# A change to a kernel

A Trainium2 kernel in Tile. Each change is traced through the code before it is run; then its result is given, and at the end why.

## The inputs

From the reference program:

~~~python
D_MODEL = 1024
BATCH = 1
SEQ = 256
DEPTH = 1
N_HEADS = 8
N_KV_HEADS = 2
HEAD_DIM = 64
WINDOW = 128
BLOCK = 128
ATTN_Q = N_HEADS * HEAD_DIM
ATTN_KV = N_KV_HEADS * HEAD_DIM
N_BUCKETS = 32
MAX_EXACT = N_BUCKETS // 2
MAX_DISTANCE = 128
GM_WIDTH = 512
GM_GROUPS = 4
GM_GROUP_DIM = GM_WIDTH // GM_GROUPS
GM_CHUNK = 128
IN_WIDTH = ATTN_Q + 2 * ATTN_KV + 2 * GM_WIDTH + 2 * D_MODEL
N_GROUPS = 4
EXPERTS_PER_GROUP = 8
N_EXPERTS = N_GROUPS * EXPERTS_PER_GROUP
TOP_K = 2
D_EXPERT = 512
MOE_BLOCK = 128
EPS = 1e-6
NEG = -1e30
DEPTH_2 = 2
CHUNK = 64
CONV_CH = 512
CONV_WIDTH = 3
GLA_HEADS = 4
GLA_DK = 64
GLA_DV = 128
GLA_KW = GLA_HEADS * GLA_DK
GLA_VW = GLA_HEADS * GLA_DV
GATE_RANK = 16
GATE_NORMALIZER = 16.0
GATE_LOG_MIN = -1.0
MIX_WIDTH = CONV_CH + GLA_VW
IN_WIDTH_2 = 3 * CONV_CH + 2 * GLA_KW + 2 * GLA_VW + GATE_RANK
D_FF = 2816
N_EXPERTS_2 = 8
D_FF_EXPERT = 2816
N_DENSE = (DEPTH_2 + 1) // 2
N_MOE = DEPTH_2 // 2
LN_EPS = 1e-5
RMS_EPS = 1e-6
def setup_inputs(seed=0):
    out = dict(first_inputs(seed))
    for name, value in second_inputs(seed + 1).items():
        if name != "x":
            out[name + "_2"] = value
    return out
def setup_inputs(seed=0):
    import zlib
    import numpy as np
    out = dict(_drawn_inputs(seed))
    spreads = {}
    factors = {'sinks': 4.456,
     'gm_ln_g': 3.038,
     'gm_ln_b': 2.764,
     'b_router_g': 8.0,
     'b_router_e': 3.885,
     'gk_b_2': 7.548,
     'gla_norm_w_2': 5.591}
    for name, (base, spread) in spreads.items():
        noise = np.random.default_rng([zlib.crc32(name.encode()), seed]).standard_normal(out[name].shape)
        drawn = base * np.exp(spread * noise) if base else spread * noise
        out[name] = jnp.asarray(drawn.astype(out[name].dtype))
    for name, factor in factors.items():
        out[name] = (out[name] * factor).astype(out[name].dtype)
    return out
~~~

## The kernel

This version passes the check below. Parts that the changes do not touch are left out, as marked.

~~~python
from contextlib import ExitStack
import numpy as np
import concourse.bass as bass
import concourse.tile as tile
from concourse import mybir
F32 = mybir.dt.float32
F32R = mybir.dt.float32r
BF16 = mybir.dt.bfloat16
I32 = mybir.dt.int32
U32 = mybir.dt.uint32
PSUM = bass.MemoryType.PSUM
DRAM = bass.MemoryType.DRAM
AF = mybir.ActivationFunctionType
OP = mybir.AluOpType
AX = mybir.AxisListType
P = 128
SEQ = 256
D = 1024
KD = D // P
NEG = -1e30
BIG = 3e38
# ... lines 22 to 30 left out
BUCKETS = [1, 2, 3, 4, 5, 6, 7, 8, 9, 10, 11, 12, 13, 14, 15, 16,
# ... lines 32 to 36 left out
def const_table():
# ... lines 38 to 45 left out
    lo = np.array([-BIG] + BUCKETS, np.float32) - 1
    hi = np.array(BUCKETS + [BIG], np.float32) - 1
# ... lines 48 to 50 left out
class Build:
    def __init__(self, tc, es, ins, out, dbg=None):
        self.tc, self.nc, self.I, self.out, self.dbg = tc, tc.nc, ins, out, dbg
        self.es = es
        self.const = es.enter_context(tc.tile_pool(name="const", bufs=1))
        self.ringp = es.enter_context(tc.tile_pool(name="ring", bufs=RING))
        self.splitp = es.enter_context(tc.tile_pool(name="split", bufs=AHEAD + 1))
        self.psum = es.enter_context(tc.tile_pool(name="psum", bufs=4, space=PSUM))
        self.dram = es.enter_context(tc.tile_pool(name="scratch", bufs=1, space=DRAM))
        self.small = es.enter_context(tc.tile_pool(name="small", bufs=2))
# ... lines 61 to 63 left out
        self.tiles = {}
        self.order = []
        self.last = {}
        self.live = {}
# ... lines 68 to 71 left out
        self.tiles[key] = parts
# ... lines 73 to 92 left out
    def run(self):
# ... lines 94 to 98 left out
        for i, (run, key, split) in enumerate(self.jobs):
            if split is not None:
                n = todo.index(i)
                while nxt < len(todo) and nxt <= n + AHEAD:
# ... lines 103 to 109 left out
                    hi = self.splitp.tile([P, 1024], F32R, name="wh", tag="wh")
                    lo = self.splitp.tile([P, 1024], F32R, name="wl", tag="wl")
# ... lines 112 to 125 left out
                hi, lo = parts.pop(i)
# ... lines 127 to 133 left out
    def ps(self, tag="mm", name=None):
        return self.psum.tile([P, 512], F32, name=name or tag, tag=tag)
# ... lines 136 to 140 left out
    def t(self, shape, name, dt=F32, bufs=None, tag=None):
        kw = {} if bufs is None else {"bufs": bufs}
        return self.pp.tile(shape, dt, name=name, tag=tag or name, **kw)
    def sm(self, shape, name, dt=F32):
        return self.small.tile(shape, dt, name=name, tag=name)
# ... lines 146 to 152 left out
    def mm(self, out, lhsT, rhs, start, stop):
        self.nc.tensor.matmul(out, lhsT=lhsT, rhs=rhs, start=start, stop=stop)
# ... lines 155 to 158 left out
    def split(self, hi, lo, x):
        nc = self.nc
        nc.scalar.activation(hi, x, AF.Copy)
        nc.vector.tensor_sub(lo, x, hi.bitcast(F32))
    def stats(self, x, eps, rms):
        nc = self.nc
        n = x.shape[1] // 512
        st = self.sm([P, n, 6], "bn_st")
        for i in range(n):
            nc.vector.bn_stats(st[:, i, :], x[:, i * 512:(i + 1) * 512])
        mv = self.sm([P, 2], "bn_mv")
        nc.vector.bn_aggr(mv, st.rearrange("p a b -> p (a b)"))
        r = self.sm([P, 1], "bn_r")
        if rms:
            nc.vector.scalar_tensor_tensor(out=r, in0=mv[:, 0:1], scalar=mv[:, 0:1], in1=mv[:, 1:2],
                                           op0=OP.mult, op1=OP.add)
# ... lines 175 to 180 left out
    def normed(self, out, x, eps, rms):
# ... lines 182 to 185 left out
        else:
            nc.vector.tensor_scalar(out=out, in0=x, scalar1=mu, scalar2=r, op0=OP.subtract, op1=OP.mult)
    def transposed(self, xn, hi, lo, A, B):
        nc = self.nc
        for jj in range(0, KD, 2):
# ... lines 191 to 195 left out
            if hi is not None:
                tmp = self.sm([P, 512], "sv").rearrange("p (a s) -> p a s", a=2)
            else:
                tmp = lo[:, jj:jj + 2, :]
            for a in range(2):
                j = jj + a
                src, dst = ps[:, a * 256:(a + 1) * 256], tmp[:, a, :]
                if a == 0:
                    nc.vector.tensor_scalar(out=dst, in0=src, scalar1=A[:, j:j + 1], scalar2=B[:, j:j + 1],
                                            op0=OP.mult, op1=OP.add)
                else:
                    nc.scalar.activation(dst, src, AF.Identity, scale=A[:, j:j + 1], bias=B[:, j:j + 1])
            if hi is not None:
                self.split(hi[:, jj:jj + 2, :], lo[:, jj:jj + 2, :], tmp)
# ... lines 210 to 214 left out
    def setup(self):
        nc, I = self.nc, self.I
# ... lines 217 to 250 left out
        self.csr = self.const.tile([P, 16, 32], F32, name="csr")
        self.ones = self.const.tile([P, P], F32, name="ones")
        nc.gpsimd.memset(self.ones, 1.0)
# ... lines 254 to 262 left out
        nc, I = self.nc, self.I
# ... lines 264 to 269 left out
    def setup2(self):
        nc = self.nc
        ps = self.ps()
        self.transpose(ps[:, 0:16], self.cc)
        cs = self.sm([P, 16], "cs")
        nc.scalar.activation(cs, ps[:, 0:16], AF.Silu)
        nc.vector.tensor_copy(self.csr, cs.unsqueeze(2).to_broadcast([P, 16, 32]))
    def setup3(self):
        ps = self.ps()
        self.transpose(ps[:, 0:P], self.vec_raw)
        self.nc.vector.tensor_copy(self.vt, ps[:, 0:P])
    def col(self, name, n):
        c = self.vcol[name]
        return self.vt[:, c:c + n]
    def ada_bias(self, i, c):
# ... lines 285 to 291 stand in the diff
            key = ("ada", i, c)
            self.weight(key, [(lambda t: t.rearrange("p (j n) -> p j n", j=KD),
                               w[:, c * 512:(c + 1) * 512].rearrange("(j p) n -> p j n", p=P))])
            def run(t, c=c):
                if c % 6 == 0:
                    self.ada_bias(i, c)
# ... lines 298 to 307 stand in the diff
                                               op0=OP.add, op1=OP.add)
                if c in (4, 5, 10, 11):
                    dst = self.grow[0 if c < 10 else 1]
                    for g in range(4):
                        o = (c % 2) * 512 + g * P
                        nc.gpsimd.partition_broadcast(dst[:, o:o + P], s[32 * g:32 * g + 1, :])
                else:
                    self.transpose(ps[:, P:2 * P], s)
                    nc.vector.tensor_copy(self.mod[i][:, c * 4:c * 4 + 4], ps[:, P:2 * P:32])
            self.job(run, key)
    def scale_shift(self, i, which, g, b=None):
# ... lines 319 to 321 left out
        A = self.sm([P, 8], "ss_a")
        nc.vector.tensor_mul(A, sc, g)
        if b is None:
            return A, sh
        B = self.sm([P, 8], "ss_b")
# ... lines 327 to 341 stand in the diff
            nc.scalar.dma_start(posq[32 * g:32 * g + 32, :, :], src.partition_broadcast(32))
        nc.gpsimd.memset(rb, 0.0)
# ... lines 344 to 365 stand in the diff
            for g in range(4):
                p0, q0 = 32 * i + 8 * g, 32 * g + 8 * i
                nc.scalar.dma_start(d1[q0:q0 + 8].rearrange("q h s -> h q s"),
                                    res[0][p0:p0 + 8].rearrange("h k (r s) -> h (k r) s", r=2))
                nc.scalar.dma_start(d0[q0:q0 + 8].rearrange("q h s -> h q s"),
                                    res[1][p0:p0 + 8].rearrange("h k (r s) -> h (k r) s", r=4))
        self.rel_d = (d0, d1)
    def first_block(self):
        nc, I, J = self.nc, self.I, self.job
# ... lines 375 to 394 left out
        def qjob(i):
            def split(t):
                return view(t, 0).rearrange("p j (two h d) -> p j two h d", two=2, d=64)[:, :, :, i, :]
            def run(wh, wl):
# ... lines 399 to 402 left out
                nc.scalar.activation(self.qT[:, i, :], ps[:, 0:SEQ], AF.Copy)
            J(run, ("win", 0), split)
        def gvjob(c, n0, dst0):
            box = {}
            for half in range(2):
                def split(t, half=half):
                    return view(t, c)[:, 4 * half:4 * half + 4, n0:n0 + 256]
                def run(wh, wl, half=half):
                    if half == 0:
                        box["ps"] = [self.ps(), self.ps()]
                    for jj in range(4):
                        j = half * 4 + jj
# ... lines 415 to 418 left out
                    if half == 1:
# ... lines 420 to 423 left out
        def begin():
            self.new_phase("blk1")
            self.setup()
            self.x = [self.const.tile([P, D], F32, name=f"x{t}") for t in range(2)]
# ... lines 428 to 444 stand in the diff
            A, B = self.scale_shift(0, 1, self.col("norm1_g", 8))
            self.transposed(self.xn, self.hh, self.hl, A, B)
            self.qT = self.t([P, 4, SEQ], "qT")
# ... lines 448 to 452 left out
            self.sga = self.t([P, 8, SEQ], "sga")
            self.sgb = self.t([P, 8, SEQ], "sgb")
            self.s1 = self.t([P, 8, 256], "s1")
            self.s0 = self.t([P, 8, 128], "s0")
            nc.gpsimd.dma_start(self.s1, self.rel_d[1])
            nc.gpsimd.dma_start(self.s0, self.rel_d[0])
            nc.gpsimd.affine_select(out=self.s1, in_=self.s1, pattern=[[0, 8], [-1, 256]], compare_op=OP.is_ge,
                                    fill=NEG, base=P, channel_multiplier=1)
            nc.gpsimd.affine_select(out=self.s1, in_=self.s1, pattern=[[0, 8], [1, 256]], compare_op=OP.is_gt,
                                    fill=NEG, base=0, channel_multiplier=-1)
            nc.gpsimd.affine_select(out=self.s0, in_=self.s0, pattern=[[0, 8], [-1, P]], compare_op=OP.is_ge,
                                    fill=NEG, base=0, channel_multiplier=1)
            self.sink = self.sm([P, 8], "sink")
# ... lines 466 to 468 left out
        wjob(1, 0, lambda ps: nc.scalar.activation(self.kT, ps, AF.Copy))
        wjob(1, 1, lambda ps: nc.scalar.activation(self.vT, ps, AF.Copy))
        for i in range(4):
            qjob(i)
        def scores1():
            for a in range(2):
                ps = [self.ps(), self.ps()]
                for i in range(2):
                    for kv in range(2):
                        r = slice(64 * kv, 64 * kv + 64)
                        self.mm(ps[kv][:, i * 256:(i + 1) * 256], self.qT[r, 2 * a + i, P:2 * P], self.kT[r, :],
                                True, True)
                for kv in range(2):
                    s = self.s1[:, kv * 4 + 2 * a:kv * 4 + 2 * a + 2, :]
                    nc.vector.scalar_tensor_tensor(out=s, in0=ps[kv].rearrange("p (a b) -> p a b", a=2), scalar=0.125,
                                                   in1=s, op0=OP.mult, op1=OP.add)
            for t in range(2):
                ps = self.ps()
                self.transpose(ps[:, 0:P], self.vT[:, t * P:(t + 1) * P])
                nc.scalar.activation(self.v[:, t, :], ps[:, 0:P], AF.Copy)
        def scores0():
            for kv in range(2):
                ps = self.ps()
                r = slice(64 * kv, 64 * kv + 64)
                for i in range(4):
                    self.mm(ps[:, i * P:(i + 1) * P], self.qT[r, i, 0:P], self.kT[r, 0:P], True, True)
                s = self.s0[:, kv * 4:kv * 4 + 4, :]
                nc.vector.scalar_tensor_tensor(out=s, in0=ps.rearrange("p (a b) -> p a b", a=4), scalar=0.125,
                                               in1=s, op0=OP.mult, op1=OP.add)
        def softmax(s, n):
            m = self.sm([P, 8], "sm_m")
            nc.vector.tensor_reduce(out=m, in_=s, axis=AX.X, op=OP.max)
            nc.vector.tensor_tensor(out=m, in0=m, in1=self.sink, op=OP.max)
            nc.vector.tensor_tensor(out=s, in0=s, in1=m.unsqueeze(2).to_broadcast([P, 8, n]), op=OP.subtract)
            nc.scalar.activation(s, s, AF.Exp)
            e = self.sm([P, 8], "sm_e")
            nc.vector.tensor_sub(e, self.sink, m)
            nc.scalar.activation(e, e, AF.Exp)
            d = self.sm([P, 8], "sm_d")
            nc.vector.tensor_reduce(out=d, in_=s, axis=AX.X, op=OP.add)
            nc.vector.tensor_add(d, d, e)
            nc.vector.reciprocal(d, d)
            nc.vector.tensor_tensor(out=s, in0=s, in1=d.unsqueeze(2).to_broadcast([P, 8, n]), op=OP.mult)
        def attend(blk):
            s, nt = (self.s1, 2) if blk else (self.s0, 1)
# ... lines 514 to 526 left out
            nc.vector.tensor_copy(self.ya[:, :, blk * P:(blk + 1) * P], ps.rearrange("p (a b) -> p a b", a=4))
# ... lines 528 to 534 left out
        def gm_w():
# ... lines 536 to 538 left out
            tril = self.cst[:, K_TRIL:K_TRIL + P].unsqueeze(1).to_broadcast([P, 4, P])
            nc.vector.tensor_tensor(out=self.gm[:, 2, :].rearrange("p (g t) -> p g t", g=4),
                                    in0=ps.rearrange("p (g t) -> p g t", g=4), in1=tril, op=OP.mult)
# ... lines 542 to 547 left out
        def gm_mix():
            for t in range(2):
# ... lines 550 to 553 left out
                sv = self.sm([P, 512], "sv")
                nc.vector.tensor_add(sv, ps, self.gm[:, 3, :])
                u = self.gu[:, :, t * P:(t + 1) * P]
                nc.vector.tensor_tensor(out=u, in0=u, in1=sv.rearrange("p (g t) -> p g t", g=4), op=OP.mult)
            self.dump("yb", self.gu)
        def gate_evac(dst, m):
            return lambda ps: nc.scalar.activation(dst()[:, m, :], ps, AF.Sigmoid)
        def gelu_evac(m):
            return lambda ps: nc.scalar.activation(self.gu[:, m, :], ps, AF.Gelu_apprx_tanh)
# ... lines 563 to 585 stand in the diff
            wjob(4, m, gate_evac(lambda: self.sga, 2 + m))
        def ya():
# ... lines 588 to 594 stand in the diff
        def ya_split():
            self.dump("ya", self.ya)
            ya = self.t([P, 2, 4, SEQ], "yas", F32R, tag="s1")
            self.yah, self.yal = ya[:, 0], ya[:, 1]
            self.split(self.yah, self.yal, self.ya)
            self.ybh = self.t([P, 4, SEQ], "ybh", F32R, tag="xn1")
            self.ybl = self.t([P, 4, SEQ], "ybl", F32R, tag="s0")
            self.split(self.ybh, self.ybl, self.gu)
# ... lines 603 to 615 stand in the diff
        self.weight("pb", [(lambda t: t.rearrange("p (i n) -> p i n", i=4),
                            I["p_b"][0].rearrange("(i p) n -> p i n", p=P))])
        def merge_job(key, q):
            def split(t):
                return t.rearrange("p (i n) -> p i n", i=4)[:, :, q * 256:(q + 1) * 256]
            def run(wh, wl):
# ... lines 622 to 629 left out
                if key == "pa":
                    nc.vector.tensor_mul(self.sga[:, sl, :], self.sga[:, sl, :], ps)
                else:
                    nc.vector.tensor_mul(self.sgb[:, sl, :], self.sgb[:, sl, :], ps)
                    nc.vector.tensor_add(self.sga[:, sl, :], self.sga[:, sl, :], self.sgb[:, sl, :])
                    self.split(self.mh[:, sl, :], self.ml[:, sl, :], self.sga[:, sl, :])
# ... lines 636 to 644 left out
        def out_jobs(key, w, lhs, kt, evac):
            for c in range(kt // 4):
# ... lines 647 to 649 left out
                for i in range(4):
# ... lines 651 to 653 left out
                    def run(wh, wl, kk=kk):
                        if kk == 0:
                            self.acc = [self.ps("acc") for _ in range(4)]
                        xh, xl = lhs()
                        for t in range(2):
                            for h in range(2):
                                sl = slice(h * 512, (h + 1) * 512)
                                self.mm3(self.acc[t * 2 + h], xh[:, kk, t * P:(t + 1) * P], xl[:, kk, t * P:(t + 1) * P],
# ... lines 662 to 666 left out
        def x1():
            for t in range(2):
                for h in range(2):
                    sl = slice(h * 512, (h + 1) * 512)
                    y = self.sm([P, 512], "sv")
# ... lines 672 to 679 stand in the diff
        for j in range(KD):
            self.mm(ps[0:n, 0:SEQ], wr[:, j, :], hT[:, j, :], j == 0, j == KD - 1)
        lt = self.t([n, SEQ], "lg_t")
        nc.vector.tensor_copy(lt, ps[0:n, 0:SEQ])
        L = self.t([P, 2, n], "lg")
        ps = self.ps()
        for t in range(2):
            self.transpose(ps[:, t * n:(t + 1) * n], lt[:, t * P:(t + 1) * P])
# ... lines 688 to 690 left out
        else:
            nc.vector.tensor_tensor(out=L, in0=src, in1=bias.unsqueeze(1).to_broadcast([P, 2, n]), op=OP.add)
# ... lines 693 to 702 left out
    def dispatch(self, tops, n, scale):
# ... lines 704 to 710 left out
        for t in range(2):
# ... lines 712 to 721 left out
            nc.vector.tensor_scalar(out=w1, in0=io, scalar1=f[:, 0:1], scalar2=e[:, 1:2], op0=OP.is_equal, op1=OP.mult)
            nc.vector.tensor_scalar(out=W[:, t, :], in0=io, scalar1=f[:, 1:2], scalar2=e[:, 2:3],
                                    op0=OP.is_equal, op1=OP.mult)
            nc.vector.tensor_add(W[:, t, :], W[:, t, :], w1)
            nc.vector.tensor_scalar(out=M[:, t, :], in0=io, scalar1=f[:, 0:1], scalar2=None, op0=OP.is_equal)
            nc.vector.scalar_tensor_tensor(out=M[:, t, :], in0=io, scalar=f[:, 1:2], in1=M[:, t, :],
                                           op0=OP.is_equal, op1=OP.add)
        nc.vector.tensor_copy(Mb, M)
        ps = self.ps()
# ... lines 731 to 735 left out
        nc.vector.tensor_scalar(out=M, in0=M, scalar1=-1e6, scalar2=1e6, op0=OP.mult, op1=OP.add)
        nc.vector.tensor_tensor(out=rk, in0=M, in1=ps[:, 0:2 * n].rearrange("p (t n) -> p t n", t=2), op=OP.add)
        nc.vector.tensor_copy(cnt, ps[:, 2 * n:3 * n])
        return W, rk, cnt
    def overflow(self, n, cap, body):
        nc, tc = self.nc, self.tc
        ci = self.t([P, n], f"ov_c{n}", I32)
        mx = self.t([P, 1], f"ov_m{n}")
        mi = self.t([P, 1], f"ov_i{n}", I32)
# ... lines 745 to 748 left out
        with tc.If(most > cap):
            with tc.For_i(0, n, 1) as e:
                count = nc.values_load(ci[0:1, bass.ds(e, 1)], min_val=0, max_val=SEQ)
                with tc.If(count > cap):
                    rk = self.t([P, 2], f"ov_r{n}")
                    w = self.t([P, 2], f"ov_w{n}")
                    nc.vector.tensor_copy(rk.unsqueeze(2), self.rk[:, :, bass.ds(e, 1)])
                    nc.vector.tensor_copy(w.unsqueeze(2), self.W[:, :, bass.ds(e, 1)])
                    body(e, rk, w)
    def ov_gather(self, rk, w, base, Pt, hi, lo, X, PT, ws):
        nc = self.nc
        for t in range(2):
            nc.vector.tensor_scalar(out=Pt[t], in0=self.iota, scalar1=float(base), scalar2=rk[:, t:t + 1], op0=OP.add,
                                    op1=OP.is_equal)
        ps = self.ps()
# ... lines 764 to 769 left out
        for j in range(KD):
            ps = self.ps()
            for t in range(2):
                sl = slice(j * P, (j + 1) * P)
                self.mm(ps[:, 0:P], hi[t][:, sl].bitcast(F32), Pt[t], t == 0, False)
                self.mm(ps[:, 0:P], lo[t][:, sl].bitcast(F32), Pt[t], False, t == 1)
            nc.vector.tensor_scalar(out=X[:, j, :], in0=ps[:, 0:P], scalar1=self.mA[:, j:j + 1],
                                    scalar2=self.mB[:, j:j + 1], op0=OP.mult, op1=OP.add)
# ... lines 778 to 781 left out
        ps = self.ps()
# ... lines 783 to 785 left out
    def first_moe(self):
        nc, I, J = self.nc, self.I, self.job
        def begin():
# ... lines 789 to 807 left out
            for t in range(2):
# ... lines 809 to 813 left out
                nc.vector.tensor_reduce(out=p, in_=z[:, 0:4], axis=AX.X, op=OP.add)
# ... lines 815 to 819 left out
                nc.vector.scalar_tensor_tensor(out=le, in0=le, scalar=BIG, in1=L[:, t, 4:36], op0=OP.mult, op1=OP.add)
# ... lines 821 to 823 left out
        def slots(Pm, rk, e0, ne, c, base, dup):
            for t in range(2):
# ... lines 826 to 828 left out
                if dup:
                    io = io.unsqueeze(1).unsqueeze(1).to_broadcast([P, ne, 2, c])
                    r = r.unsqueeze(2).unsqueeze(2).to_broadcast([P, ne, 2, c])
# ... lines 832 to 835 left out
        self.slots = slots
# ... lines 837 to 913 left out
        J(lambda: setattr(self, "acc", [self.ps("acc") for _ in range(4)]))
        for e in range(NE1):
# ... lines 916 to 921 left out
            def proj(t, e=e, a=0, box=box):
# ... lines 923 to 926 left out
                w3 = t.rearrange("p (j n) -> p j n", j=KD)
# ... lines 928 to 960 left out
            def down(t, e=e, box=box):
                w3 = t.rearrange("p (i n) -> p i n", i=4)
# ... lines 963 to 989 left out
    def norm_in(self, l, which, rms, g, b, hi, lo, f32=None, xn=None):
# ... lines 991 to 1002 left out
    def gain(self, xn, g, b):
# ... lines 1004 to 1006 left out
        if b is not None:
            rb = self.t([P, D], "row_b")
            self.bcast_row(rb, b)
        for t in range(2):
            nc.gpsimd.tensor_mul(self.x[t], xn[t], rg)
            if b is not None:
                nc.gpsimd.tensor_add(self.x[t], self.x[t], rb)
    def residual(self, acc, grow):
        nc = self.nc
        for t in range(2):
            for h in range(2):
                sl = slice(h * 512, (h + 1) * 512)
                y = self.sm([P, 512], "sv")
                nc.vector.tensor_mul(y, acc(t, h), grow[:, sl])
                nc.vector.scalar_tensor_tensor(out=self.x[t][:, sl], in0=self.x[t][:, sl], scalar=ALPHA, in1=y,
                                               op0=OP.mult, op1=OP.add)
    def mixer(self, l):
        nc, I, J = self.nc, self.I, self.job
        w = I["w_in_2"][l]
        def begin():
# ... lines 1027 to 1029 left out
            if l == 0:
                g, b = ("final_g", I["final_g"].unsqueeze(0)), None
# ... lines 1032 to 1055 left out
        def vjobs():
            box = {}
            for q in range(4):
                def split(t, q=q):
                    return t.rearrange("p (j n) -> p j n", j=KD)[:, 2 * q:2 * q + 2, :]
                def run(wh, wl, q=q):
                    if q == 0:
                        box["ps"] = [self.ps(), self.ps()]
# ... lines 1064 to 1068 left out
                    if q == 3:
                        self.v2 = self.t([P, 2, 512], "v2", tag="xn0")
                        for t in range(2):
                            nc.scalar.activation(self.v2[:, t, :], box["ps"][t], AF.Copy)
# ... lines 1073 to 1076 left out
        def gate():
# ... lines 1078 to 1088 left out
            nc.vector.tensor_scalar(out=t1, in0=t1, scalar1=1.0 / 16.0, scalar2=-1.0, op0=OP.mult, op1=OP.max)
# ... lines 1090 to 1093 left out
            nc.vector.tensor_tensor_scan(flat(t0), mask, flat(t1), 0.0, OP.mult, OP.add)
            self.b, self.t1, self.t2 = t0, t1, t2
        def qk():
# ... lines 1097 to 1099 left out
            nc.vector.scalar_tensor_tensor(out=self.q2, in0=self.q2, scalar=0.125, in1=self.t2, op0=OP.mult, op1=OP.mult)
            self.kin = self.t([P, 2, SEQ], "kin")
            nc.scalar.activation(self.kin, self.b, AF.Exp, scale=-1.0)
            nc.vector.tensor_mul(self.kin, self.kin, self.k2)
            t1 = self.t1.rearrange("p c (n s) -> p (c n) s", s=64)
            nc.vector.tensor_tensor(out=t1, in0=bl.to_broadcast([P, 8, 64]), in1=b4, op=OP.subtract)
            nc.scalar.activation(self.t1, self.t1, AF.Exp)
            nc.vector.tensor_mul(self.t1, self.t1, self.k2)
            self.dec = self.t([P, 8], "dec")
            nc.scalar.activation(self.dec.unsqueeze(2), bl, AF.Exp)
        def gla_scores():
            self.sT = self.t([P, 2, 512], "sT", tag="row_b")
            nc.gpsimd.memset(self.sT, 0.0)
            mask = self.cst[:, K_GLA:K_GLA + P].bitcast(I32).unsqueeze(1).to_broadcast([P, 4, P])
# ... lines 1114 to 1128 left out
            nc.scalar.activation(self.ko, pt, AF.Copy)
        def gla_state():
            self.st = [None] + [self.t([P, 2, 256], f"st{n}") for n in range(1, 4)]
            for n in range(3):
# ... lines 1133 to 1137 left out
                for c in range(2):
# ... lines 1139 to 1141 left out
                    else:
                        nc.vector.scalar_tensor_tensor(out=self.st[n + 1][:, c, :], in0=self.st[n][:, c, :],
                                                       scalar=self.dec[:, c * 4 + n:c * 4 + n + 1], in1=kv,
                                                       op0=OP.mult, op1=OP.add)
        def gla_out():
            self.o = self.t([P, 2, 512], "o")
            sq = []
            for r in range(2):
                rr = slice(64 * r, 64 * r + 64)
                ps = self.ps()
                for c in range(2):
                    h = 2 * c + r
                    for t in range(2):
                        o = ps[:, (c * 2 + t) * P:(c * 2 + t + 1) * P]
                        self.mm(o, self.v2[:, t, h * P:(h + 1) * P], self.sT[:, r, (c * 2 + t) * P:(c * 2 + t + 1) * P],
                                True, False)
                        for n in (2 * t, 2 * t + 1):
                            if n:
                                self.mm(o[:, (n % 2) * 64:(n % 2) * 64 + 64], self.st[n][rr, c, r * P:(r + 1) * P],
                                        self.q2[rr, c, n * 64:(n + 1) * 64], False, n % 2 == 1)
                nc.vector.tensor_copy(self.o[:, r, :], ps)
                s = self.sm([P, 512], "sv")
                nc.scalar.activation(s, ps, AF.Square)
                sq.append(s)
            self.sq = sq
        def gla_norm():
            for r in range(2):
                ps = self.ps()
                self.mm(ps, self.ones, self.sq[r], True, True)
                nc.vector.tensor_scalar(out=self.sq[r], in0=ps, scalar1=1.0 / P, scalar2=RMS_EPS,
                                        op0=OP.mult, op1=OP.add)
                nc.scalar.activation(self.sq[r], self.sq[r], AF.Sqrt)
                nc.vector.reciprocal(self.sq[r], self.sq[r])
                nc.vector.tensor_mul(self.o[:, r, :], self.o[:, r, :], self.sq[r])
        def gla_y():
            gw = self.col(f"gla_w{l}", 1)
            for r in range(2):
                nc.vector.scalar_tensor_tensor(out=self.y[:, 4 + r:8:2, :],
                                               in0=self.o[:, r, :].rearrange("p (c s) -> p c s", c=2), scalar=gw,
                                               in1=self.sg[:, r:4:2, :], op0=OP.mult, op1=OP.mult)
# ... lines 1182 to 1186 left out
        def ev(name, m):
            return lambda o: nc.scalar.activation(getattr(self, name)[:, m, :], o, AF.Copy)
        wjob(6, 0, 16, glow)
        J(gate)
        def alloc():
            self.q2 = self.t([P, 2, SEQ], "q2")
            self.k2 = self.t([P, 2, SEQ], "k2")
            self.z = self.t([P, 4, SEQ], "z", tag="row_g")
            self.y = self.t([P, KD, SEQ], "y")
        J(alloc)
        for m in range(2):
            wjob(3, m, P, ev("q2", m))
# ... lines 1199 to 1212 stand in the diff
        wjob(1, 2, P, ev("z", 2))
        wjob(1, 3, P, ev("z", 3))
        J(gla_out)
        def conv(m):
            def f(o):
# ... lines 1218 to 1221 left out
                for k in (1, 2):
                    c = (2 - k) * 4 + m
                    nc.vector.scalar_tensor_tensor(out=y[:, k:], in0=z[:, :SEQ - k], scalar=w[:, c:c + 1], in1=y[:, k:],
# ... lines 1225 to 1238 stand in the diff
                k = len(self.jobs) - 1
                run0 = self.jobs[k][0]
                def first(wh, wl, run0=run0):
                    self.sg = self.t([P, 4, SEQ], "sg", tag="xn1")
# ... lines 1243 to 1257 stand in the diff
        def begin():
            self.new_phase("ffn")
            self.uh = self.t([P, KD, SEQ], "uh", F32R)
# ... lines 1261 to 1265 left out
        for c in range(6):
# ... lines 1267 to 1274 left out
            for m in range(nm):
                for a, key in enumerate(("fg", "fu")):
                    def split(t, n=n, m=m):
                        return t[:, :KD * n].rearrange("p (j n) -> p j n", j=KD)[:, :, m * P:(m + 1) * P]
                    def run(wh, wl, m=m, a=a, box=box, nm=nm):
                        if a == 0:
                            box["ps"] = self.ps()
# ... lines 1282 to 1290 left out
                            nc.scalar.activation(box["s"], ps[:, 0:256], AF.Silu)
                        else:
                            H = self.t([P, SEQ], "fH", bufs=2)
# ... lines 1294 to 1301 stand in the diff
                def run(wh, wl, m=m, c=c, box=box):
                    k = c * 4 + m
                    if k == 0:
                        self.acc = [self.ps("acc") for _ in range(4)]
                    H, Hh = box["Hl"], box["Hh"]
                    for t in range(2):
                        for h in range(2):
                            sl = slice(h * 512, (h + 1) * 512)
# ... lines 1310 to 1317 stand in the diff
        NC = 6
        def begin():
            self.new_phase("moe2")
# ... lines 1321 to 1337 left out
        def gather(b):
# ... lines 1339 to 1342 left out
            for jj in range(0, KD, 2):
# ... lines 1344 to 1351 left out
                tmp = self.sm([P, 512], "sv").rearrange("p (a s) -> p a s", a=2)
                for a in range(2):
                    j = jj + a
                    src = ps[:, a * 256:(a + 1) * 256]
                    if a == 0:
                        nc.vector.tensor_scalar(out=tmp[:, a, :], in0=src, scalar1=self.mA[:, j:j + 1],
                                                scalar2=self.mB[:, j:j + 1], op0=OP.mult, op1=OP.add)
# ... lines 1359 to 1363 left out
        def proj_jobs(e, c, box):
            n = min(512, FF2 - c * 512)
            nj = 1024 // n
            for a, key in enumerate(("g2", "u2")):
                for q in range(KD // nj):
                    def split(t, n=n, q=q, nj=nj):
                        return t[:, :KD * n].rearrange("p (j n) -> p j n", j=KD)[:, q * nj:(q + 1) * nj, :]
                    def run(wh, wl, a=a, q=q, nj=nj, n=n):
                        _, Xh, Xl = self.batch[e // 2]
                        s0 = slice((e % 2) * C2, (e % 2) * C2 + C2)
                        if q == 0:
                            box[a] = self.ps()
                        for jj in range(nj):
                            j = q * nj + jj
                            self.mm3(box[a][:, 0:n], Xh[:, j, s0], Xl[:, j, s0], wh[:, jj, :], wl[:, jj, :],
                                     j == 0, j == KD - 1)
                        if q == KD // nj - 1:
                            if a == 0:
                                box["s"] = self.t([P, 512], "ns")
# ... lines 1383 to 1387 left out
        def turn(e, c, box):
            n = min(512, FF2 - c * 512)
            def run():
# ... lines 1391 to 1393 left out
                hi = self.t([P, 512], "nTh", F32R)
                lo = self.t([P, 512], "nTl", F32R)
                nc.scalar.activation(hi[:, 0:n], ps[:, 0:n], AF.Copy)
                nc.vector.tensor_sub(lo[:, 0:n], ps[:, 0:n], hi[:, 0:n].bitcast(F32))
                box["T"] = (hi, lo)
            J(run)
        def down_jobs(e, c, box, eb):
            n = min(512, FF2 - c * 512)
            nm = n // P
            for m in range(nm):
                def split(t, m=m, nm=nm):
                    return t[:, :nm * D].rearrange("p (i n) -> p i n", i=nm)[:, m:m + 1, :]
                def run(wh, wl, m=m):
                    k = c * 4 + m
                    if k == 0:
                        eb["Y"] = [self.ps("acc"), self.ps("acc")]
                    hi, lo = box["T"]
                    for h in range(2):
                        sl = slice(h * 512, (h + 1) * 512)
                        self.mm3(eb["Y"][h], hi[:, m * P:(m + 1) * P], lo[:, m * P:(m + 1) * P],
                                 wh[:, 0, sl], wl[:, 0, sl], k == 0, k == FF2 // P - 1)
                J(run, ("d2", e, c), split)
        def weights_of_slots(e, eb):
            def run():
# ... lines 1418 to 1424 left out
                nc.scalar.activation(PT, ps[:, 0:256], AF.Copy)
                ws = self.sm([P, 1], "mws")
# ... lines 1427 to 1429 left out
        def finish(e, eb):
            def run():
                Yh = self.t([P, D], "nYh", F32R, tag="row_g")
                Yl = self.t([P, D], "nYl", F32R, tag="row_b")
                for h in range(2):
                    sl = slice(h * 512, (h + 1) * 512)
                    nc.scalar.activation(Yh[:, sl], eb["Y"][h], AF.Copy, scale=eb["ws"])
                    nc.vector.scalar_tensor_tensor(out=Yl[:, sl], in0=eb["Y"][h], scalar=eb["ws"],
                                                   in1=Yh[:, sl].bitcast(F32), op0=OP.mult, op1=OP.subtract)
# ... lines 1439 to 1452 left out
        def many():
            def body(e, rk, w):
# ... lines 1455 to 1459 left out
                acc = [self.ps("acc"), self.ps("acc")]
                for c in range(NC):
                    n = min(512, FF2 - c * 512)
                    gu = []
                    for src in (wg, wu):
                        ps = self.ps()
                        for half in range(2):
                            wt = self.t([P, 4, 512], "ov_wt", tag=("nxth", "nxtl")[half])
                            nc.sync.dma_start(wt[:, :, 0:n], src[bass.ds(e, 1), half * 512:(half + 1) * 512,
# ... lines 1469 to 1500 left out
        waiting = None
# ... lines 1502 to 1531 left out
        def end():
            self.residual(lambda t, h: self.facc[t][:, h * 512:(h + 1) * 512], self.grow[1])
            rg = self.t([P, D], "nrg", tag="nxth")
            rb = self.t([P, D], "nrb", tag="nxtl")
# ... lines 1536 to 1576 left out
~~~

## The check

Each version is built for the chip and then run in the instruction-level simulator with its race detector on. The run must end, and the outputs must be finite and agree with the reference within bounds. A version can fail by a data race, a semaphore race, a deadlock, NaN or inf, wrong values, a read of memory that it has not written, or a refusal by the build. The simulator fills memory that was never written with NaN and refuses most reads of bytes that still belong to an earlier tile. Tile gives a tile its slot at its first write; tiles of one tag take their slots in the order in which the code first writes them, while other ready work may be reordered; a deadlock over slots is found when the kernel is built. The race detector takes semaphore waits and drains, with what follows from them, as order. Queue order serves between TensorE's matmuls and transposes, except in the row-tile case below; on another engine it does not order a compute instruction's write after an earlier compute instruction's read, whatever the distance. It also counts as data races, when nothing orders them, two engines on one PSUM bank and 32-partition quadrant, reads included; two matmuls from different row tiles of one tiling mode into one bank and quadrant; and two Pool instructions in which different Q7 cores both read or both write the same 16 partitions, the cores being counted from each operand's start partition. A wait on an engine's compute instruction covers its earlier compute instructions. Most reads of SBUF or PSUM bytes last written under another tensor's name are refused, padding included.

## Change 1, to the kernel above

~~~diff
--- before.py
+++ after.py
@@ -285,7 +285,7 @@
         ap = self.I["b_ada"][0:1, :] if i == 0 else self.I["ada_b_2"][i - 1:i, :]
         self.nc.gpsimd.dma_start(self.bias_a[0:P:32, :, :],
                                  ap[:, c * 512:(c + 6) * 512].rearrange("o (c g n) -> (o g) c n", g=4, n=P))
-    def ada_jobs(self, i, chunks, grow=None):
+    def ada_jobs(self, i, chunks, vector=False):
         nc = self.nc
         w = self.I["w_ada"][0] if i == 0 else self.I["ada_w_2"][i - 1]
         for c in chunks:
@@ -298,10 +298,22 @@
                 w3 = t.rearrange("p (j n) -> p j n", j=KD)
                 ps = self.ps()
                 o = 0 if i == 0 else 8
-                for j in range(KD):
+                if vector:
+                    acc = self.sm([P, 512], "sv")
+                    for j in range(KD):
+                        cs = self.csr[:, o + j, 0:1]
+                        if j == 0:
+                            nc.vector.tensor_scalar_mul(acc, w3[:, j, :], cs)
+                        else:
+                            nc.vector.scalar_tensor_tensor(out=acc, in0=w3[:, j, :], scalar=cs, in1=acc,
+                                                           op0=OP.mult, op1=OP.add)
                     for g in range(4):
-                        self.mm(ps[32 * g:32 * g + 32, 0:P], self.csr[:, o + j, :], w3[:, j, g * P:(g + 1) * P],
-                                j == 0, j == KD - 1)
+                        self.mm(ps[32 * g:32 * g + 32, 0:P], self.ones[:, 0:32], acc[:, g * P:(g + 1) * P], True, True)
+                else:
+                    for j in range(KD):
+                        for g in range(4):
+                            self.mm(ps[32 * g:32 * g + 32, 0:P], self.csr[:, o + j, :], w3[:, j, g * P:(g + 1) * P],
+                                    j == 0, j == KD - 1)
                 s = self.sm([P, P], "ada_s")
                 plus = 1.0 if (c in (2, 3, 8, 9) or (i > 0 and c in (4, 5, 10, 11))) else 0.0
                 nc.vector.scalar_tensor_tensor(out=s, in0=ps[:, 0:P], scalar=plus, in1=self.bias_a[:, c % 6, :],
@@ -327,15 +339,16 @@
         nc.vector.tensor_mul(B, sc, b)
         nc.vector.tensor_add(B, B, sh)
         return A, B
-    def rel_bias_lookup(self):
+    def rel_bias_begin(self):
         nc, I = self.nc, self.I
         posk = self.t([P, SEQ], "posk", I32, tag="kT")
         npk = self.t([P, SEQ], "npk", I32, tag="vT")
         pr = self.t([P, 3, 32], "posq", I32, tag="v")
         posq, rb = pr[:, 0:2, :], pr[:, 2, :].bitcast(F32)
-        res = [self.t([P, 4, 512], "rel_r1", tag="sga"), self.t([P, 2, 512], "rel_r0", tag="sgb")]
-        nb = self.t([P, 4, 512], "rel_n", I32, tag="s1")
-        lb = self.t([P, 2, 512], "rel_l", tag="s0")
+        self.rel_in = npk, posq, rb
+        self.rel_r = [self.t([P, 4, 512], "rel_r1", tag="sga"), self.t([P, 2, 512], "rel_r0", tag="sgb")]
+        self.rel_n = self.t([P, 2, 2, 512], "rel_n", I32, tag="s1")
+        self.rel_l = [self.t([P, 2, 512], "rel_l0", tag="s0"), self.t([P, 2, 512], "rel_l1", tag="qT")]
         nc.scalar.dma_start(posk, I["positions"][0].partition_broadcast(P))
         for g in range(4):
             src = I["positions"][0].rearrange("(b g q) -> g b q", b=2, g=4)[g]
@@ -344,22 +357,27 @@
         for g in range(4):
             nc.scalar.dma_start(rb[32 * g:32 * g + 32, 8 * g:8 * g + 8], I["rel_bias"])
         nc.vector.tensor_scalar(out=npk, in0=posk, scalar1=-1, scalar2=None, op0=OP.bitwise_xor)
+    def rel_bias_step(self, k):
+        nc = self.nc
+        npk, posq, rb = self.rel_in
         lo, hi = self.cst[:, K_T:K_T + 1], self.cst[:, K_T + 1:K_T + 2]
-        for k in range(6):
-            ps = self.ps()
-            for i in range(4):
-                n, lt = nb[:, i, :], lb[:, i % 2, :]
-                if k < 4:
-                    q0, nq, ns, blk = i * 8 + k * 2, 2, 256, 1
-                else:
-                    q0, nq, ns, blk = i * 8 + (k - 4) * 4, 4, 128, 0
-                n3 = n.rearrange("p (q s) -> p q s", q=nq)
-                nc.gpsimd.tensor_tensor(out=n3, in0=posq[:, blk, q0:q0 + nq].unsqueeze(2).to_broadcast([P, nq, ns]),
-                                        in1=npk[:, 0:ns].unsqueeze(1).to_broadcast([P, nq, ns]), op=OP.add)
-                nc.vector.tensor_scalar(out=lt, in0=n, scalar1=hi, scalar2=None, op0=OP.is_lt)
-                nc.vector.scalar_tensor_tensor(out=lt, in0=n, scalar=lo, in1=lt, op0=OP.is_ge, op1=OP.mult)
-                self.mm(ps[32 * i:32 * i + 32, :], rb, lt, True, True)
-            nc.vector.tensor_copy(res[k // 4][:, k % 4, :], ps)
+        blk, nq, ns, k0 = (1, 2, 256, k) if k < 4 else (0, 4, 128, k - 4)
+        ps = self.ps()
+        for half in range(2):
+            n, lt = self.rel_n[:, half], self.rel_l[half]
+            q = posq[:, blk, :].rearrange("p (i q) -> p i q", i=4)[:, 2 * half:2 * half + 2, k0 * nq:(k0 + 1) * nq]
+            nc.gpsimd.tensor_tensor(out=n.rearrange("p i (q s) -> p i q s", q=nq),
+                                    in0=q.unsqueeze(3).to_broadcast([P, 2, nq, ns]),
+                                    in1=npk[:, 0:ns].unsqueeze(1).unsqueeze(1).to_broadcast([P, 2, nq, ns]), op=OP.add)
+            nc.vector.tensor_scalar(out=lt, in0=n, scalar1=hi, scalar2=None, op0=OP.is_lt)
+            nc.vector.scalar_tensor_tensor(out=lt, in0=n, scalar=lo, in1=lt, op0=OP.is_ge, op1=OP.mult)
+            for i in range(2):
+                c = 2 * half + i
+                self.mm(ps[32 * c:32 * c + 32, :], rb, lt[:, i, :], True, True)
+        nc.scalar.activation(self.rel_r[k // 4][:, k % 4, :], ps, AF.Copy)
+    def rel_bias_store(self):
+        nc = self.nc
+        res = self.rel_r
         d1 = self.dram.tile([P, 8, 256], F32, name="rel_d1")
         d0 = self.dram.tile([P, 8, 128], F32, name="rel_d0")
         for i in range(4):
@@ -428,17 +446,21 @@
             for t in range(2):
                 nc.scalar.dma_start(self.x[t], I["x"][0, t * P:(t + 1) * P, :])
             self.grow = [self.const.tile([P, D], F32, name=f"grow{i}") for i in range(2)]
+            self.rel_bias_begin()
             self.setup2()
         def begin2():
-            self.setup3()
             self.xn = [self.t([P, D], f"xn{t}") for t in range(2)]
             for t in range(2):
                 self.normed(self.xn[t], self.x[t], RMS_EPS, True)
-            self.rel_bias_lookup()
+            self.setup3()
         J(begin)
-        self.ada_jobs(0, range(0, 2))
+        self.ada_jobs(0, [0])
         J(begin2)
-        self.ada_jobs(0, range(2, 4))
+        for c in range(1, 4):
+            J(lambda k=2 * c - 2: self.rel_bias_step(k))
+            J(lambda k=2 * c - 1: self.rel_bias_step(k))
+            self.ada_jobs(0, [c])
+        J(self.rel_bias_store)
         def make_h():
             self.hh = self.t([P, KD, SEQ], "hh", F32R)
             self.hl = self.t([P, KD, SEQ], "hl", F32R)
@@ -563,23 +585,23 @@
         J(gm_load)
         J(self.setup_routers)
         J(scores1)
-        self.ada_jobs(0, [4])
+        self.ada_jobs(0, [4], True)
         wjob(1, 2, gelu_evac(0))
         J(scores0)
         wjob(1, 3, gelu_evac(1))
         wjob(2, 0, gelu_evac(2))
         J(lambda: softmax(self.s1, 256))
         wjob(2, 1, gelu_evac(3))
-        self.ada_jobs(0, [5])
+        self.ada_jobs(0, [5], True)
         gvjob(2, 256, 0)
         J(lambda: softmax(self.s0, 128))
         J(gm_w)
-        self.ada_jobs(0, [6])
+        self.ada_jobs(0, [6], True)
         gvjob(3, 0, 256)
         J(gm_ln)
         wjob(3, 2, gate_evac(lambda: self.sga, 0))
         wjob(3, 3, gate_evac(lambda: self.sga, 1))
-        self.ada_jobs(0, [7])
+        self.ada_jobs(0, [7], True)
         wjob(4, 0, gate_evac(lambda: self.sga, 2))
         J(gm_mix)
         for m in range(1, 4):
@@ -588,7 +610,7 @@
             self.ya = self.t([P, 4, SEQ], "ya", tag="qT")
             attend(1)
         J(ya)
-        self.ada_jobs(0, [8])
+        self.ada_jobs(0, [8], True)
         for m in range(2):
             wjob(5, m, gate_evac(lambda: self.sga, 6 + m))
         J(lambda: attend(0))
@@ -603,13 +625,13 @@
         for m in range(2):
             wjob(5, 2 + m, gate_evac(lambda: self.sgb, m))
         J(ya_split)
-        self.ada_jobs(0, [9])
+        self.ada_jobs(0, [9], True)
         for m in range(4):
             wjob(6, m, gate_evac(lambda: self.sgb, 2 + m))
-        self.ada_jobs(0, [10])
+        self.ada_jobs(0, [10], True)
         for m in range(2):
             wjob(7, m, gate_evac(lambda: self.sgb, 6 + m))
-        self.ada_jobs(0, [11])
+        self.ada_jobs(0, [11], True)
         pa = I["p_a"][0].rearrange("(two i p) n -> two p i n", two=2, p=64)
         self.weight("pa", [(lambda t, r=r: t[64 * r:64 * r + 64, :].rearrange("p (i n) -> p i n", i=4), pa[r])
                            for r in range(2)])
@@ -672,8 +694,8 @@
                     nc.vector.tensor_mul(y, self.acc[t * 2 + h], self.grow[0][:, sl])
                     nc.vector.tensor_add(self.x[t][:, sl], self.x[t][:, sl], y)
                 self.dump(f"x1_{t}", self.x[t])
-        self.ada_jobs(1, range(4))
         out_jobs("wo", I["w_o"][0], lambda: (self.mh, self.ml), 8, x1)
+        self.ada_jobs(1, range(6))
     def logits(self, hT, wr, n, bias):
         nc = self.nc
         ps = self.ps()
@@ -1199,14 +1221,8 @@
         for m in range(2):
             wjob(3, 2 + m, P, ev("k2", m))
         J(qk)
-        if l == 0:
-            self.ada_jobs(1, [4])
-        else:
-            self.ada_jobs(2, [10, 11])
         vjobs()
         J(gla_scores)
-        if l == 0:
-            self.ada_jobs(1, [5])
         wjob(1, 0, P, ev("z", 0))
         wjob(1, 1, P, ev("z", 1))
         J(gla_state)
@@ -1225,14 +1241,14 @@
                                                    op0=OP.mult, op1=OP.add)
             return f
         if l == 0:
-            self.ada_jobs(1, [6])
+            self.ada_jobs(1, [6], True)
         for m in range(2):
             wjob(2, m, P, conv(m))
         J(gla_norm)
         for m in range(2, 4):
             wjob(2, m, P, conv(m))
         if l == 0:
-            self.ada_jobs(1, [7])
+            self.ada_jobs(1, [7], True)
         for m in range(4):
             wjob(5, m, P, (lambda o, m=m: nc.scalar.activation(self.sg[:, m, :], o, AF.Silu)))
             if m == 0:
@@ -1243,15 +1259,20 @@
                     run0(wh, wl)
                 self.jobs[k] = (first,) + self.jobs[k][1:]
         if l == 0:
-            self.ada_jobs(1, [8])
+            self.ada_jobs(1, [8], True)
         for m in range(4):
             wjob(0, m, P, (lambda o, m=m: nc.vector.tensor_mul(self.y[:, m, :], self.y[:, m, :], o)))
         J(gla_y)
         if l == 0:
-            self.ada_jobs(1, [9])
+            self.ada_jobs(1, [9], True)
         def after():
             self.residual(lambda t, h: self.acc[t * 2 + h], self.grow[0])
         self.out_jobs(("wout", l), I["w_out_2"][l], lambda: (self.yh, self.yl), 8, after)
+        if l == 0:
+            self.ada_jobs(1, [10, 11])
+            self.ada_jobs(2, range(3))
+        else:
+            self.ada_jobs(2, range(8, 12))
     def ffn(self):
         nc, I, J = self.nc, self.I, self.job
         wg, wu, wd = I["ffn_w_gate_2"][0], I["ffn_w_up_2"][0], I["ffn_w_down_2"][0]
@@ -1294,8 +1315,6 @@
                             nc.vector.tensor_mul(H, box["s"], ps[:, 256:512])
                             self.split(box["Hh"][:, m, :], box["Hl"][:, m, :], H)
                     J(run, (key, c), split)
-            more = [(1, 10), (1, 11)] + [(2, i) for i in range(10)]
-            self.ada_jobs(more[2 * c][0], [more[2 * c][1]])
             for m in range(nm):
                 def split(t, m=m, nm=nm):
                     return t[:, :nm * D].rearrange("p (i n) -> p i n", i=nm)[:, m:m + 1, :]
@@ -1310,8 +1329,8 @@
                             self.mm3(self.acc[t * 2 + h], Hh[:, m, t * P:(t + 1) * P], H[:, m, t * P:(t + 1) * P],
                                      wh[:, 0, sl], wl[:, 0, sl], k == 0, k == NF - 1)
                 J(run, ("fd", c), split)
-            self.ada_jobs(more[2 * c + 1][0], [more[2 * c + 1][1]])
         J(lambda: self.residual(lambda t, h: self.acc[t * 2 + h], self.grow[1]))
+        self.ada_jobs(2, range(3, 8))
     def second_moe(self):
         nc, I, J = self.nc, self.I, self.job
         wg, wu, wd = I["moe_w_gate_2"][0], I["moe_w_up_2"][0], I["moe_w_down_2"][0]
~~~

### Trace

1. The diff in order.
 - `ada_jobs` gains `vector=False`. Its vector branch takes `acc` from pool `small`, tag "sv", chains eight VectorE operations, then runs four fp32 matmuls with `self.ones[:, 0:32]` into a `ps()` bank.
 - `rel_bias_lookup` becomes `rel_bias_begin`, `rel_bias_step(k)` and `rel_bias_store`. `rel_n` is [P,2,2,512] on tag s1, and `rel_l` uses tags s0 and qT. Evacuation moves to ScalarE.
 - `begin`/`begin2` and the job order change: `setup3` comes later, and two steps precede each of chunks 1 to 3.
 - `ada_jobs(0,[4])` to `[11]` become vector jobs.
 - `ada_jobs(1, range(4))` becomes `range(6)` and moves after the `wo` jobs.
 - In `mixer`, the (1,4), (1,5) and (2,10..11) jobs leave their places; (1,6) to (1,9) become vector jobs; (1,10), (1,11) and the (2,*) jobs move to the ends of phases.
 - `ffn` loses its interleaved ada jobs and gets `range(3, 8)` at its end.

2. Does the vector arithmetic give the same row? The old sum over j and p is `csr[p, o+j] * w3[p, j, n]`. The new `acc[p, n]` sums over j for each partition, with scalar `self.csr[:, o + j, 0:1]`, a [P,1] fp32 column. `csr` holds one value repeated 32 times by `to_broadcast([P, 16, 32])`, so column 0 is that value. A matmul with 32 columns of ones then sums over p and repeats the result on 32 output partitions. For g=0, 1 and 3 the outputs are partitions 0-31, 32-63 and 96-127, and the columns of `acc` are 0-127, 128-255 and 384-511. `ones` is set by `nc.gpsimd.memset(self.ones, 1.0)` in `setup`. Each matmul has start and stop true, and each column group is its own quadrant, so the PSUM page of the Trainium skill puts them in separate zero regions. The values agree up to rounding.

3. Does `rel_bias_step` index as before? At k=0, half=0, `q` is rows i=0,1 at q 0:2, the former `i * 8 + 0`. At k=3, half=1, i=2,3 at 6:8, the former `i*8+6`. At k=5, `k0`=1 and nq=4 give 4:8, the former `i*8+4`. The output view is [P,2,nq,ns] with nq*ns = 512 both ways. All three operands stay int32 in SBUF, so the GpSimd add keeps the exact form that the skill describes. Matmuls go to partitions 32c with c = 0..3, and the ScalarE copy reads fp32 PSUM into fp32 SBUF. It closes.

4. Are the aliases in the phase pool ordered? `rel_l1` on tag qT is 1024 floats, the same as qT [P,4,256]. Its last reader is step 5's matmul; qT is first written in `qjob`, several jobs later. `rel_n` is 2048 floats, equal to s1's [8,256]. `rel_r` on sga and sgb is read by the DMAs of `rel_bias_store`, before the sga and sgb gates are written. `posk`, `npk` and `posq` are written in `begin` before any step. The csr writer is `setup2` in `begin`, ahead of every ada job. These close.

5. Do moved jobs overwrite `grow` or `bias_a` too early? (1,4) and (1,5) write `grow[0]` after the `wo` jobs, whose last evacuation `x1` reads it. (2,4) and (2,5) come at the end of `ffn`, after mixer 0's `after`. `bias_a` is loaded at c=0 and c=6 of each set, and the sets run in sequence: (1,6..11), (2,0..5), (2,6..11). It closes.

6. Who else holds tag "sv"? `self.small` has `bufs=2` and `sm` passes no other count, so "sv" has two slots. Most users take and finish one inside a job: `x1`, `gm_mix`, `transposed`, `residual`. `gla_out` does not: for r=0 and r=1 it does `s = self.sm([P, 512], "sv")`, writes it by the Square activation, and keeps both in `self.sq`. Those two occupy both slots until `gla_norm`, which uses `self.sq[r]` up to `nc.vector.tensor_mul(self.o[:, r, :], self.o[:, r, :], self.sq[r])`.

7. What runs between them? The jobs in order are `J(gla_out)`, then for l == 0 `self.ada_jobs(1, [6], True)`, then `wjob(2, 0)` and `wjob(2, 1)`, then `J(gla_norm)`. Before the change, (1,6) took no "sv" tile. Now its `acc` is the third, first written by `tensor_scalar_mul(acc, ...)`. That write needs the slot of `sq[0]`, released only after `gla_norm`'s r=0 multiply.

8. Can `gla_norm` be scheduled ahead of the waiting `acc`, since other ready work may be reordered? Its first instruction is `self.mm(ps, self.ones, self.sq[r], True, True)` into a new `self.ps()` tile, tag "mm". The (1,6) job also takes a "mm" tile, whose first write is the matmul `self.mm(ps[32 * g:32 * g + 32, 0:P], self.ones[:, 0:32], acc[...], True, True)`. Tiles of one tag are first written in code order, so `gla_norm`'s `ps` must follow the ada `ps`.
 The ring is:
 - `acc` waits for the release of `sq[0]`;
 - that release waits for `gla_norm`'s multiply, which depends on its ones matmul;
 - that matmul's `ps` waits its turn behind the ada `ps`;
 - the ada `ps` waits for `acc`.
 Four "mm" buffers do not help, because the order of first writes is what binds. Nor does any schedule of VectorE break it.

9. The other vector jobs, briefly. (1,7) comes after `gla_norm`, so both `sq` tiles have been released by instructions earlier in code order. (1,8) and (1,9) are likewise clear. In the first block, `gm_mix` and `transposed` hold "sv" only inside their own job, so jobs 4 to 11 find a slot.

10. Weighing. The arithmetic, the relative-bias split, the aliases and the moved chunks all close. The slot ring around (1,6) in mixer 0 follows from printed lines on every schedule, and it is met while slots are assigned, before any simulation. The forecast is that the build finds a deadlock over the "sv" and "mm" slots.

Verdict before the run: it deadlocks (chance of passing: 4 in 100).

### Result

The version deadlocked.

~~~text
DeadlockException: Deadlock detected!
Tile w_6372 (needed by I-6373, InstDMACopy from kernel.py::84) is waiting for a slot of tag 'w' (without tag= or offset=, a tile's tag is its name) of pool 'ring' (bufs=5); all of that tag's slots are held by w_5793, w_5902, w_5994, w_6114, w_6218.
Tile sv_6355 (needed by I-6356, InstTensorScalarPtr from kernel.py::306) is waiting for a slot of tag 'sv' (without tag= or offset=, a tile's tag is its name) of pool 'small' (bufs=2); all of that tag's slots are held by sv_6337, sv_6351.
Tile wh_6407 (needed by I-6409, InstActivation from kernel.py::119) is waiting for a slot of tag 'wh' (without tag= or offset=, a tile's tag is its name) of pool 'split' (bufs=3); all of that tag's slots are held by wh_6264, wh_6294, wh_6374.
If the tiles on a line above must be live at the same time, raise bufs= for their tag or give some of them another tag.
  line 1590, in kernel: with tile.TileContext(nc) as tc, tc.manual_schedule(), ExitStack() as es:
~~~

## Trying a fix

Steps 6 to 8 found this fault. sv_6355, needed by I-6356, is the `acc` of (1,6); sv_6337 and sv_6351 are the two Square tiles in `self.sq`. The blocked 'w' and 'wh' lines are likely followers. A repair must put (1,6) behind `gla_norm`.

~~~diff
--- before.py
+++ after.py
@@ -1241,6 +1241,4 @@
                                                    op0=OP.mult, op1=OP.add)
             return f
-        if l == 0:
-            self.ada_jobs(1, [6], True)
         for m in range(2):
             wjob(2, m, P, conv(m))
@@ -1249,5 +1247,5 @@
             wjob(2, m, P, conv(m))
         if l == 0:
-            self.ada_jobs(1, [7], True)
+            self.ada_jobs(1, [6, 7], True)
         for m in range(4):
             wjob(5, m, P, (lambda o, m=m: nc.scalar.activation(self.sg[:, m, :], o, AF.Silu)))
~~~

No vector job now stands between `gla_out` and `gla_norm`, so `acc` of (1,6) waits only on multiplies earlier in code order. Chunk 6 still precedes 7 to 9, and so does its load of `bias_a`; no space is added. Two adjacent ada weights now share the ring of five, as in other ranges. What remains is a fault behind the deadlock, in the new relative-bias steps or in a left-out holder of "sv"; neither looks likely. Chance of passing: 85 in 100.

The patched version passed the check.

The run confirms that with (1,6) behind `gla_norm` the build finds slots for all tiles and the outputs agree; the patched version was not run on a chip. The patch cures the fault for the check. It gives up the place of (1,6) between `gla_out` and `gla_norm`, but no vector job. The try's sentence that a repair must put (1,6) behind `gla_norm` is too strict: the squares in `gla_out` could leave tag "sv" instead. The try only guessed, as it said, that the 'w' and 'wh' lines follow.

## Why change 1 failed

The rule is that of slots: a tile gets its slot at its first write, and tiles of one tag are first written in code order. A job that stands between a holder and its releaser, and that the releaser cannot overtake, may therefore ask only for slots that are free without the releaser.

Before the change the same two squares filled "sv" just as fully, but the (1,6) job between `gla_out` and `gla_norm` took no "sv" tile, so its matmuls waited for neither square.

On a chip. The build stops while the instructions are being ordered, so no program exists and nothing reaches a chip.

The trace in hindsight. Steps 6 to 8 decided it: two slots, both held across jobs, a third request between, and the "mm" order that keeps `gla_norm` behind.

Step 4's claim that qT is first written in `qjob` and step 9's clearing of `gm_mix` and `transposed` rested partly on left-out lines. The result shows `acc` waiting while the two squares hold both "sv" slots. It lists no tile that waits for an "mm" slot, so step 10's forecast of a deadlock over "mm" slots as well was wrong in that word: by step 8 "mm" binds by its order of first writes, which the messages do not print. The patched version shows that the other moved and vector jobs build and run. The trace did not foresee the 'w' and 'wh' lines.

To carry over. When a job inserted between two others takes a tile of a shared tag, count the tiles of that tag that the earlier job keeps alive for the later one against `bufs`, and check whether a written order fixed by `tc.manual_schedule()`, another tag's first-write order, or a dependence on the inserted job, stops the later job from going first.
